# A change to a kernel

A Trainium2 kernel in raw Bass. Each change is traced through the code before it is run; then its result is given, and at the end why.

## The inputs

From the reference program:

~~~python
D_MODEL = 1024
BATCH = 1
SEQ = 256
DEPTH = 2
GRID_W = 64
CTX_LEN = 256
N_MIXERS = 2
N_GDN_LAYERS = (DEPTH + 1) // 2
N_SWA_LAYERS = DEPTH // 2
GDN_HEADS = 8
GDN_DK = D_MODEL // GDN_HEADS
GDN_DV = GDN_DK
GDN_WIDTH = GDN_HEADS * GDN_DK
GDN_CONV = 5
GDN_CHUNK = 64
GDN_IN_WIDTH = 4 * GDN_WIDTH + 4 * GDN_HEADS
SWA_Q_HEADS = 16
SWA_KV_HEADS = 4
SWA_GROUP = SWA_Q_HEADS // SWA_KV_HEADS
SWA_HEAD_DIM = D_MODEL // SWA_Q_HEADS
SWA_Q_WIDTH = SWA_Q_HEADS * SWA_HEAD_DIM
SWA_KV_WIDTH = SWA_KV_HEADS * SWA_HEAD_DIM
WINDOW = 128
ATTN_BLOCK = 128
ROPE_BASE = 10000.0
ROPE_AXIS_DIM = SWA_HEAD_DIM // 2
PEER_HEADS = 8
N_KEYS = 128
N_EXPERTS = N_KEYS * N_KEYS
PEER_TOPK = 16
PEER_D_KEY = 256
PEER_HALF = PEER_D_KEY // 2
PEER_BLOCK = 128
ADA_CHUNKS = 6
RMS_EPS = 1e-6
NEG_INF = -1e30
F32 = jnp.float32
DEPTH_2 = 1
EPS = 1e-6
ROPE_THETA = 10000.0
NEG = -1e30
M_HEADS = 4
M_DQK = 64
M_DV = 128
M_CHUNK = 64
M_CONV = 4
M_QK = M_HEADS * M_DQK
M_V = M_HEADS * M_DV
def setup_inputs(seed=0):
    out = dict(first_inputs(seed))
    for name, value in second_inputs(seed + 1).items():
        if name != "x":
            out[name + "_2"] = value
    return out
def setup_inputs(seed=0):
    import zlib
    import numpy as np
    out = dict(_drawn_inputs(seed))
    spreads = {}
    factors = {'norm1_g': 3.672,
     'gdn_norm_g': 4.63,
     'swa_sinks': 64.0,
     'norm1_w_2': 4.556,
     'm_conv_b_2': 64.0,
     'm_igate_b_2': 64.0,
     'm_out_norm_w_2': 23.82,
     'q_norm_w_2': 8.0,
     'kcmp_norm_w_2': 41.208,
     'kslc_norm_w_2': 22.202,
     'kwin_norm_w_2': 8.0,
     'cmp_k_pe_2': 50.835,
     'cmp_v_pe_2': 36.863,
     'merge_gate_b_2': 22.861,
     'norm2_w_2': 11.156,
     'ffn_conv_b_2': 22.906}
    for name, (base, spread) in spreads.items():
        noise = np.random.default_rng([zlib.crc32(name.encode()), seed]).standard_normal(out[name].shape)
        drawn = base * np.exp(spread * noise) if base else spread * noise
        out[name] = jnp.asarray(drawn.astype(out[name].dtype))
    for name, factor in factors.items():
        out[name] = (out[name] * factor).astype(out[name].dtype)
    return out
~~~

## The kernel

This version passes the check below. Parts that the changes do not touch are left out, as marked.

~~~python
from contextlib import ExitStack
import numpy as np
import concourse.bass as bass
from concourse import mybir
F32 = mybir.dt.float32
F32R = mybir.dt.float32r
U32 = mybir.dt.uint32
BF16 = mybir.dt.bfloat16
ALU = mybir.AluOpType
ACT = mybir.ActivationFunctionType
AX = mybir.AxisListType
MUL, ADD, SUB, MAX = ALU.mult, ALU.add, ALU.subtract, ALU.max
BIG = 1e30
EPS = 1e-6
RING = 3
MORE, DEEP = 3, 73
# ... lines 17 to 23 stand in the diff
        self.value = 0
        self.after = {}
class Op:
    def __init__(self, ins):
        self.ins = ins
    def then_inc(self, signal, event, by=1):
        signal.value += by
        signal.after[event] = signal.value
        if self.ins is not None:
            self.ins.then_inc(signal.handle, by)
class Queue:
# ... lines 35 to 38 left out
    def wait_ge(self, signal, event):
        if not self.real:
            return
        value = signal.after[event]
        if self.past.get(signal, 0) < value:
            self.e.wait_ge(signal.handle, value)
            self.past[signal] = value
    def drain(self):
        return Op(self.e.drain() if self.real else None)
    def dma(self, dst, src):
        return Op(self.e.dma_start(dst, src) if self.real else None)
class Vec(Queue):
    def tt(self, out, a, b, op):
        return Op(self.e.tensor_tensor(out, a, b, op) if self.real else None)
# ... lines 53 to 74 left out
    def dot(self, out, a, b, acc):
        return Op(self.e.tensor_tensor_reduce(out, a, b, 1.0, 0.0, MUL, ADD, acc) if self.real else None)
# ... lines 77 to 79 left out
    def act(self, out, a, func, bias=0.0, scale=1.0, acc=None):
        if not self.real:
            return Op(None)
        if acc is None:
            return Op(self.e.activation(out, a, func, bias=bias, scale=scale))
        return Op(self.e.activation(out, a, func, bias=bias, scale=scale, accum_out=acc))
# ... lines 86 to 88 left out
    def mm(self, out, l, r, start, stop, skip=False):
        return Op(self.e.matmul(out, l, r, start=start, stop=stop, skip_group_check=skip) if self.real else None)
# ... lines 91 to 93 left out
        self.mm(out, l[0], r[0], start, False, skip=skip)
        self.mm(out, l[0], r[1], False, False, skip=skip)
        return self.mm(out, l[1], r[0], False, stop, skip=skip)
# ... lines 97 to 106 left out
    at, out = 0, {}
# ... lines 108 to 123 left out
def plan(d):
# ... lines 125 to 137 left out
    def ada(n, q):
        src = d["ada"][256 * q:256 * q + 256, 512 * n:512 * n + 512]
        out.append((("ada", n, q), src.rearrange("(c p) n -> p c n", p=128), 1024, True))
    for n in range(4):
        for q in range(4):
            ada(n, q)
# ... lines 144 to 152 stand in the diff
        add("u", 128, (l,))
        add("v", 128, (l,))
# ... lines 155 to 168 left out
    return out
class Memory:
# ... lines 171 to 176 stand in the diff
    def alloc(self, stack, name, shape, dt=F32):
        size = 4
        for n in shape[1:]:
            size *= n
        at = self.at
        self.at = (at + size + 31) // 32 * 32
        assert self.at <= self.top, (name, self.at)
# ... lines 184 to 189 stand in the diff
    def alloc_top(self, name, shape):
# ... lines 191 to 196 stand in the diff
    def hbm(self, name, shape):
        if name not in self.scratch:
            self.scratch[name] = self.nc.dram_tensor(name, shape, F32, kind="Internal").ap()
        return self.scratch[name]
class Signals:
    def __init__(self, nc):
        self.nc = nc
        self.made = {}
    def __call__(self, name):
        if name not in self.made:
            self.made[name] = Signal(self.nc.alloc_semaphore(name))
# ... lines 208 to 211 left out
def program(nc, d):
    mem = Memory(nc)
# ... lines 214 to 220 left out
def issue(nc, d, mem, S, bank, real, ctx):
# ... lines 222 to 226 left out
    alloc = mem.alloc
    def pair(st, name, shape):
        return alloc(st, name + "h", shape, F32R), alloc(st, name + "l", shape, F32R)
    def bc(ap, shape):
        return ap.broadcast_to(shape)
    def v4(ps):
        return ps[:, :].rearrange("p (c t) -> p c t", c=4)
# ... lines 234 to 240 left out
    XT = alloc(ctx, "XT", [128, 8, 512])
# ... lines 242 to 244 left out
    mod = alloc(ctx, "mod", [128, 2, 48, 2])
    gsc = alloc(ctx, "gsc", [128, 2, 2, 8, 2])
    eps = alloc(ctx, "eps", [128, 4])
    hi = alloc(ctx, "hi", [128, AHEAD, 1024], F32R)
    lo = alloc(ctx, "lo", [128, AHEAD, 1024], F32R)
    def sm(name):
        a, w = SMALL[name]
        return small[:, a:a + w]
# ... lines 253 to 266 left out
    stream = plan(d)
    at = {t[0]: i for i, t in enumerate(stream)}
    slots = [ring[:, i, :] for i in range(RING)]
    slots += [mem.alloc_top(f"ring{i}", [128, 1024])[:, :] for i in range(MORE)]
    arrived = [S(f"arrived{i}") for i in range(RING + MORE)]
    s_hi, s_lo_dve, s_lo_pool, s_used = S("hi_ready"), S("lo_ready_dve"), S("lo_ready_pool"), S("tile_used")
    def slot(i):
        return i % (RING + MORE) if i < DEEP else i % RING
    before, pair_of, pair_before = {}, {}, {}
    inside, in_pair = {}, {}
    splits, rank = [], {}
    for i, (_, _, _, whole) in enumerate(stream):
        before[i] = inside.get(slot(i))
        inside[slot(i)] = i
        if not whole:
# ... lines 282 to 284 left out
            rank[i] = len(splits)
            splits.append(i)
# ... lines 287 to 293 stand in the diff
            if j is not None:
                if j in release:
                    sp.wait_ge(*release[j])
# ... lines 297 to 300 left out
            dst = slots[slot(i)][:, 0:w]
            if len(src.shape) == 3:
                dst = dst.rearrange("p (a b) -> p a b", a=src.shape[1])
# ... lines 304 to 313 stand in the diff
            act.wait_ge(arrived[slot(t)], t)
            if pair_before[t] is not None:
                act.wait_ge(s_used, pair_before[t])
            act.cp(hi[:, k, 0:w], slots[slot(t)][:, 0:w]).then_inc(s_hi, t)
    def lo_to(i, last=None):
        while split["lo"] < min(rank[i] + AHEAD, len(splits)):
            t = splits[split["lo"]]
            if t > i + REACH or last is not None and t > last:
                break
            split["lo"] += 1
            k, w = pair_of[t], stream[t][2]
            e = dve if lo_signal(t) is s_lo_dve else pool
            e.wait_ge(s_hi, t)
            e.tt(lo[:, k, 0:w], slots[slot(t)][:, 0:w], hi[:, k, 0:w].bitcast(F32), SUB).then_inc(lo_signal(t), t)
# ... lines 328 to 330 left out
    def proj_pe(tiles, h, a, z, ps, free, ready=None, front=1):
# ... lines 332 to 334 left out
        for c in range(8):
            cs = slice(c * 128, (c + 1) * 128)
# ... lines 337 to 344 left out
        for n in range(front, len(tiles)):
            w = tile(tiles[n])
            free(n)
            for c in range(8):
                cs = slice(c * 128, (c + 1) * 128)
# ... lines 350 to 353 left out
    def down_pe(tiles, rhs, banks):
        for n, i in enumerate(tiles):
            w = tile(i)
            r = rhs(n)
            for m in range(8):
                cs = slice(m * 128, (m + 1) * 128)
# ... lines 360 to 362 left out
    def tok_pe(name, n, steps, h, tiles, ps, free):
        c = 0
        for j, w in enumerate(steps):
            i = at[(name, j)]
            x = tile(i)
            if j == 0:
                for tt in tiles:
                    free(tt)
            for q in range(w):
                ws = (x[0][:, q * n:(q + 1) * n], x[1][:, q * n:(q + 1) * n])
                for tt in tiles:
                    ts = slice(tt * 128, (tt + 1) * 128)
# ... lines 375 to 383 stand in the diff
        ready(c)
        if c >= 2:
            act.wait_ge(s_sum, (name, c - 2))
        act.act(n_sq[c % 2][:, 0:z - a], XT[:, c, a:z], ACT.Square).then_inc(s_sq, (name, c))
    def norm_sum(name, c, a, z, b):
        pe.wait_ge(s_sq, (name, c))
        pe.mm(bank[b][:, 0:z - a], ones, n_sq[c % 2][:, 0:z - a], c == 0, c == 7).then_inc(s_sum, (name, c))
# ... lines 391 to 393 left out
    def norm_high(name, h, a, spans):
        for c in range(8):
            act.wait_ge(s_xn, (name, c))
# ... lines 397 to 405 left out
    def norm_apply(name, h, a, z, spans):
        def low(c):
# ... lines 408 to 412 left out
            op.then_inc(s_xn, (name, "low", c))
        for c in range(8):
            if c >= 3:
                dve.wait_ge(s_xn, (name, "low", c - 3))
            for lo_, hi_, scale, shift in spans:
                v = slice(lo_ - a, hi_ - a)
                op = dve.stt(n_xn[c % 3][:, v], XT[:, c, lo_:hi_], scale[:, c:c + 1], n_rs[:, v], MUL, MUL)
            op.then_inc(s_xn, (name, c))
            if c >= 1:
                low(c - 1)
        low(7)
# ... lines 424 to 430 stand in the diff
        pe.wait_ge(arrived[slot(i)], i)
        for j in range(2):
            op = pe.mm(bank[b][:, :], cond[:, 2 * q + j, :], slots[slot(i)][:, 512 * j:512 * j + 512],
                       q == 0 and j == 0, q == 3 and j == 1)
        op.then_inc(s_used, i)
    def ada_evict(n, b):
        act.wait_ge(s_used, at[("ada", n, 3)])
        if n >= 2:
            act.wait_ge(s_col, n - 2)
        act.cp(rows[n % 2][0:2, :], bank[b][0:2, :]).then_inc(s_row, n)
    def ada_turn(n, b, col):
        pe.wait_ge(s_row, n)
        for k in range(4):
            op = pe.mm(bank[b][:, col + 2 * k:col + 2 * k + 2], rows[n % 2][0:2, k * 128:(k + 1) * 128], ident[0:2, 0:2],
                       True, True)
        op.then_inc(s_col, n)
    def ada_bias(m, z, b, tag):
        dve.tt(mod[:, 0, m:z, :], bank[b][:, 0:2 * (z - m)].rearrange("p (n j) -> p n j", j=2),
               bc(sm("adab0")[:, m:z].unsqueeze(2), (128, z - m, 2)), ADD).then_inc(s_mod, tag)
    def ada_scale(l, q, tag, js=(0, 1)):
        dve.wait_ge(s_mod, tag)
        for j in js:
            op = dve.stt(gsc[:, l, q, :, j], mod[:, l, 24 * q + 8:24 * q + 16, j], 1.0, sm(f"n{q + 1}g{l}"), ADD, MUL)
        op.then_inc(s_mod, (l, q))
# ... lines 455 to 495 left out
    def gdn_project(qT, kT, vT, zT, decay, gc):
# ... lines 497 to 500 left out
        g, beta, Gc, nGc, Gl, cd, eG, bG, kd = decay
        with ExitStack() as st:
# ... lines 503 to 507 left out
            abT = inv[0]
            ab = alloc(st, "g_ab", [128, 4, 32])
# ... lines 510 to 515 stand in the diff
            qk = [qT[:, n, :] for n in range(8)] + [kT[:, n, :] for n in range(8)]
            AB, SUM = 4, 3
            ROOT = (12, 20)
            def tensor():
# ... lines 520 to 538 left out
                for n in proj_pe(w_in, h, 0, 512, lambda n: bank[n % 4], free, normed("g1"), 3):
# ... lines 540 to 563 left out
                    if n == ROOT[0]:
                        pe.wait_ge(s_gate, "Gl")
                    for k in range(2):
# ... lines 567 to 580 stand in the diff
                    act.wait_ge(s_conv, n)
                    dst = (qT, kT, vT)[n // 8][:, n % 8, :].rearrange("p (s t) -> p s t", s=2)
                    act.act(dst, acc[n % 2][:, :, :], ACT.Silu).then_inc(s_silu, n)
# ... lines 584 to 587 left out
                    act.act(sq[j % 2][:, :], qk[j], ACT.Square).then_inc(s_sq, j)
                def root(k):
                    act.wait_ge(s_norm, 8 * k + 7)
# ... lines 591 to 597 stand in the diff
                    if 1 <= n <= 24:
                        silu(n - 1)
                    if 2 <= n <= 17:
                        square(n - 2)
# ... lines 602 to 609 stand in the diff
                        act.act(ea[:, :], sm("alog"), ACT.Exp).then_inc(s_exp, "ea")
                        act.wait_ge(s_gate, "biased")
                        act.act(tx[1][:, :, :], tx[0][:, :, :], ACT.Abs).then_inc(s_exp, "abs")
# ... lines 613 to 616 left out
                    if n == AB + 7:
                        act.wait_ge(s_gate, "kd")
# ... lines 619 to 624 left out
            def vector():
                norm_apply("g1", h, 0, 512, spans)
                cw = sm("convw")
                full = (128, 4, 16)
                def conv(n):
                    p = bank[n % 4][:, :].rearrange("p (s t) -> p s t", s=2)
                    x = acc[n % 2]
                    dve.wait_ge(s_used, w_in[n])
# ... lines 633 to 636 left out
                    for q in (0, 1, 3, 4):
                        o = q - 2
                        to = slice(max(0, -o), 256 - max(0, o))
                        of = slice(max(0, o), 256 + min(0, o))
                        dve.wait_ge(s_conv, (n, before_))
# ... lines 642 to 647 stand in the diff
                def scale(j):
# ... lines 649 to 655 stand in the diff
                    if n < 24:
                        conv(n)
# ... lines 658 to 660 left out
                    if n == AB + 1:
# ... lines 662 to 664 left out
                        dve.tt(tx[0][:, :, :], ab[:, :, 0:16], bc(sm("dtb").unsqueeze(1), full), ADD).then_inc(s_gate, "biased")
                    if n == AB + 3:
                        dve.wait_ge(s_exp, "ln")
                        dve.stt(tx[0][:, :, :], tx[0][:, :, :], 0.0, tx[2][:, :, :], MAX, ADD).then_inc(s_gate, "softplus")
                        dve.wait_ge(s_gate, "softplus")
                        dve.stt(g[:, :, :], tx[0][:, :, :], -1.0, bc(ea[:, :].unsqueeze(1), full), MUL, MUL).then_inc(s_gate, "g")
                    if n == AB + 6:
# ... lines 672 to 677 left out
                        dve.tt(kd[:, :, :], Gl[:, :, :], Gc[:, :, :], SUB).then_inc(s_gate, "kd")
                    if n == AB + 8:
                        dve.wait_ge(s_exp, "eG")
                        dve.tt(bG[:, :, :], eG[:, :, :], beta[:, :, :], MUL)
                    for k in range(2):
                        if n == ROOT[k] - 1:
                            inverse(k)
# ... lines 685 to 699 stand in the diff
        g, beta, Gc, nGc, Gl, cd, eG, bG, kd = decay
        s_mm, s_copy, s_vec, s_mask = S("head_mm"), S("head_copied"), S("head_vec"), S("head_masked")
        with ExitStack() as st:
            def gk(name):
                a, w = GDNC[name]
                return gc[:, a:a + w]
# ... lines 706 to 714 stand in the diff
            cs = [slice(c * 128, (c + 1) * 128) for c in range(4)]
            def parts(hd):
# ... lines 717 to 723 stand in the diff
                    pe.tr(ps[0][:, cs[c]], kT[:, hd, cs[c]], ident)
                    op = pe.tr(ps[1][:, cs[c]], vT[:, hd, cs[c]], ident)
                op.then_inc(s_mm, (hd, "kv"))
                yield True
                for b, x in ((2, kT), (3, qT)):
                    for c in range(4):
                        op = pe.mm(ps[b][:, cs[c]], kT[:, hd, cs[c]], x[:, hd, cs[c]], True, True)
                    op.then_inc(s_mm, (hd, "kk" if b == 2 else "qk"))
                    yield True
                for dr in range(2):
                    pe.wait_ge(s_vec, (hd, "kt") if dr == 0 else (hd, "bv"))
# ... lines 735 to 737 left out
                    op.then_inc(s_mm, (hd, "decay", dr))
# ... lines 739 to 749 left out
                for s in range(1, 7):
                    for dr in range(2):
                        pe.wait_ge(s_mask, (hd, s, dr))
                        pe.wait_ge(s_vec, (hd, "XT", s - 1, dr))
                        if s > 1:
                            pe.wait_ge(s_copy, (hd, "X", s - 1, dr))
                        for c in range(4):
                            op = pe.mm(ps[dr][:, cs[c]], (D)[:, dr, c], XT_[:, dr, c], True, True)
                        op.then_inc(s_mm, (hd, "Y", s, dr))
                    yield True
                    for dr in range(2):
                        pe.wait_ge(s_copy, (hd, "Y", s, dr))
                        if s == 1:
                            pe.wait_ge(s_vec, (hd, "aq", 1))
                        for c in range(4):
                            op = pe.mm(ps[2 + dr][:, cs[c]], X[:, dr, c], DT[:, dr, c], True, True)
                        op.then_inc(s_mm, (hd, "XT", s, dr))
                    yield True
                    if s < 6:
                        for dr in range(2):
                            pe.wait_ge(s_vec, (hd, "XT", s, dr))
                            for c in range(4):
                                op = pe.tr(ps[dr][:, cs[c]], XT_[:, dr, c], ident)
# ... lines 773 to 781 stand in the diff
                for n in range(4):
                    for dr in range(2):
# ... lines 784 to 790 stand in the diff
                        op = pe.mm(b[:, 0:128], XT_[:, dr, c], bv[:, dr, c], True, n == 0)
                        if n:
                            op = pe.mm(b[:, 0:128], X[:, dr, c], D[:, :, n - 1][:, dr], False, True)
                        op.then_inc(s_mm, (hd, "vn", n, dr))
                    yield True
                    for dr in range(2):
                        c = order[dr][n]
                        pe.wait_ge(s_copy, (hd, "vn", n, dr))
# ... lines 799 to 805 stand in the diff
                        if n:
                            op = pe.mm(ps[0][:, cs[c]], D[:, :, n - 1][:, dr], qd[:, dr, c], False, False, skip=True)
# ... lines 808 to 814 stand in the diff
                for _ in range(5):
                    yield True
                for dr in range(2):
                    col = dr * 8 + hd
# ... lines 819 to 822 left out
                    op.then_inc(s_copy, (hd, "D", dr))
# ... lines 824 to 832 left out
                for s in range(1, 7):
                    for dr in range(2):
                        act.wait_ge(s_mm, (hd, "Y", s, dr))
                        if s == 1:
                            act.wait_ge(s_vec, (hd, "aq", dr))
                        act.cp(DT[:, dr], v4(ps[dr])).then_inc(s_copy, (hd, "Y", s, dr))
                    yield True
                    yield True
                    if s < 6:
                        for dr in range(2):
                            act.wait_ge(s_mm, (hd, "flip", s, dr))
                            act.cp(X[:, dr], v4(ps[dr])).then_inc(s_copy, (hd, "X", s, dr))
                        yield True
                for dr in range(2):
                    act.wait_ge(s_mm, (hd, "w", dr))
                    act.cp(X[:, dr], v4(ps[2 + dr]), scale=-1.0).then_inc(s_copy, (hd, "w", dr))
                    yield True
                for n in range(4):
                    for dr in range(2):
                        act.wait_ge(s_mm, (hd, "vn", n, dr))
                        act.cp(vn[:, n % 2, dr], ps[1 + dr][:, 0:128]).then_inc(s_copy, (hd, "vn", n, dr))
# ... lines 854 to 860 stand in the diff
                    if hd >= 2:
                        dve.wait_ge(s_mm, (hd - 2, "o", 3, 1))
                    dve.tt(D[:, dr], v4(ps[dr]), bc(gk(m1).unsqueeze(1), full), ADD)
                    dve.tt(DT[:, dr], v4(ps[dr]), bc(gk(m2).unsqueeze(1), full), SUB).then_inc(s_vec, (hd, "DT", dr))
                def strict(dr):
                    col = dr * 8 + hd
                    dve.wait_ge(s_copy, (hd, "D", dr))
                    dve.wait_ge(s_mm, (hd, "kk"))
                    for c in range(4):
                        op = dve.stt(LM[:, dr, c], ps[2][:, cs[c]], beta[:, c, col:col + 1], D[:, dr, c], MUL, MUL)
                    op.then_inc(s_vec, (hd, "LM", dr))
                def queries(dr):
                    dve.wait_ge(s_copy, (hd, "decayed", dr))
                    dve.wait_ge(s_mm, (hd, "qk"))
                    dve.tt(aq[:, dr], v4(ps[3]), DT[:, dr], MUL).then_inc(s_vec, (hd, "aq", dr))
                    dve.wait_ge(s_copy, (hd, "eG", dr))
                    dve.tt(qd[:, dr], qd[:, dr], qT[:, hd, :].rearrange("p (c t) -> p c t", c=4), MUL).then_inc(s_vec, (hd, "qd", dr))
                def first(dr):
# ... lines 879 to 887 left out
                for dr in range(2):
                    col = dr * 8 + hd
# ... lines 890 to 912 left out
                for s in range(1, 7):
                    yield True
                    for dr in range(2):
                        dve.wait_ge(s_mm, (hd, "XT", s, dr))
                        dve.tt(XT_[:, dr], XT_[:, dr], v4(ps[2 + dr]), SUB).then_inc(s_vec, (hd, "XT", s, dr))
# ... lines 918 to 930 stand in the diff
                        for dr in range(2):
                            c = order[dr][n]
                            col = dr * 8 + hd
                            b = ps[3 if dr == 0 else 1]
                            dve.wait_ge(s_mm, (hd, "S", n, dr))
                            if n == 0:
                                op = dve.cp(D[:, :, n][:, dr], b[:, 0:128])
                            else:
                                dve.wait_ge(s_vec, (hd, "S", n - 1, dr))
                                op = dve.stt(D[:, :, n][:, dr], D[:, :, n - 1][:, dr], cd[:, c, col:col + 1],
                                             b[:, 0:128], MUL, ADD)
                            op.then_inc(s_vec, (hd, "S", n, dr))
                    yield True
# ... lines 944 to 954 stand in the diff
                    yield True
                    yield True
# ... lines 957 to 960 left out
                for s in range(2, 7):
                    yield True
                    for dr in range(2):
                        pool.wait_ge(s_mm, (hd, "Y", s - 1, dr))
# ... lines 965 to 982 left out
    def gdn_norms(st, name, srcs, scales, then=None, finish=()):
# ... lines 984 to 1027 left out
    def gdn_out(O, zT):
        s_oh, s_ol, s_add = S("gdn_out_hi"), S("gdn_out_lo"), S("gdn_added")
        first = at[("gdn_out", 0)]
        with ExitStack() as st:
# ... lines 1032 to 1037 left out
            def low(n):
# ... lines 1039 to 1046 left out
            g0, g1 = mods(0, 0, 0)[2], mods(0, 0, 1)[2]
# ... lines 1048 to 1106 left out
    def peer_up(l, nt, name, h, A, G, R, ga, groups):
        s_keys, s_q, s_score, s_top = S("keys_loaded"), S("query_copied"), S("score_sum"), S("routed")
        s_pick, s_exp, s_turn = S("picked"), S("gate_exp"), S("route_turned")
        s_both, s_mm, s_put = S("gate_columns"), S("gates_product"), S("gates_put")
# ... lines 1111 to 1119 left out
        first = scr(8192)
# ... lines 1121 to 1147 left out
        wq = [at[("wq", l, i)] for i in range(16)]
# ... lines 1149 to 1157 left out
        last = max(i for i in behind if behind[i])
        assert sum(len(x) for x in behind.values()) == n_groups
        fetch = min(last + 4, 126)
        def tensor():
# ... lines 1162 to 1185 left out
            for i in range(128):
# ... lines 1187 to 1192 left out
                for c in range(8):
                    cs = slice(c * 128, (c + 1) * 128)
# ... lines 1195 to 1354 left out
        def low():
# ... lines 1356 to 1363 left out
    def peer_down(l, nt, name, Ag, Gg, av, halves, groups, then, late):
        s_act, s_res = S("expert_act"), S("expert_added")
        after, b_sum = then
# ... lines 1367 to 1373 left out
        def tensor():
            for i in range(128):
# ... lines 1376 to 1378 left out
                for m in range(8):
                    if i == 0 and 4 <= m // per:
                        pe.wait_ge(S("expert_gelu"), (name, 120 + m // per))
                    cs = slice(m * 128, (m + 1) * 128)
# ... lines 1383 to 1431 left out
    def ada_late(st):
        s_load = [S(f"late_loaded{i}") for i in range(4)]
        s_row, s_silu, s_dot = S("late_cond_loaded"), S("late_cond"), S("late_dot")
        row = alloc(st, "late_row", [128, 2, 1024])
        tiles = [alloc(st, f"late_w{i}", [128, 1024]) for i in range(4)]
        rest = [alloc(st, f"late_out{i}", [128, 512])[:, :].bitcast(BF16) for i in range(2)]
        dots = alloc(st, "late_dots", [128, 80])
# ... lines 1439 to 1443 left out
        def load(i):
            if i == 0:
                act.dma(row[:, :, :], d["crow"]).then_inc(s_row, 0, 16)
            if i == 4:
                act.wait_ge(s_row, 0)
                act.act(row[:, :, :], row[:, :, :], ACT.Silu).then_inc(s_silu, 0)
            if i % 2 == 0 and i < 112:
# ... lines 1451 to 1457 stand in the diff
                if k == 0:
                    dve.wait_ge(s_silu, 0)
                dve.wait_ge(s_load[k % 4], k)
                for j, col in enumerate(used[k]):
                    if col >= 2:
                        dve.wait_ge(s_dot, col - 2)
                    dve.dot(rest[col % 2], tiles[k % 4][:, :], row[:, j, :], dots[:, col:col + 1]).then_inc(s_dot, col)
            if i == 118:
                dve.wait_ge(s_dot, 79)
                dve.tt(mod[:, 0, 40:48, :], dots[:, 0:16].rearrange("p (m j) -> p m j", j=2),
                       bc(sm("adab0")[:, 40:48].unsqueeze(2), (128, 8, 2)), ADD)
                dve.tt(mod[:, 1, 0:16, :], dots[:, 16:48].rearrange("p (m j) -> p m j", j=2),
                       bc(sm("adab1")[:, 0:16].unsqueeze(2), (128, 16, 2)), ADD)
                dve.tt(mod[:, 1, 16:48, 0], dots[:, 48:80], sm("adab1")[:, 16:48], ADD).then_inc(s_mod, "late")
                ada_scale(1, 0, "late")
                ada_scale(1, 1, "late", (0,))
        return load, dot
    def swa():
        s_load, s_raw, s_rot, s_sin = S("swa_constants"), S("swa_copied"), S("swa_rotated"), S("swa_swapped")
        s_qk, s_vec, s_exp, s_add = S("swa_mm"), S("swa_vec"), S("swa_act"), S("swa_added")
        first = at[("swa_in", 0)]
        out = at[("swa_out", 0)]
        W = 5
# ... lines 1481 to 1680 left out
    def hybrid():
        with ExitStack() as st:
            c_ = alloc(st, "b_c", [128, NNSAC])
            s_load = S("nsa_constants")
# ... lines 1685 to 1720 left out
    def hybrid_project(st, h, t, bk):
        s_out, s_conv, s_silu = S("hybrid_copied"), S("hybrid_conv"), S("hybrid_silu")
        s_sq, s_mm, s_vec = S("heads_square"), S("heads_mm"), S("heads_vec")
# ... lines 1724 to 1735 left out
        cs, ec = t["cs"], t["ec"]
        s_load = S("nsa_constants")
        four = (128, 2, 4)
        tiles = [at[("w_in2", n)] for n in HYBRID_FIRST]
# ... lines 1740 to 1963 left out
    def attend(st, h, t, bk, hmp, on):
        s_mem = S("memory_vec")
        s_qk, s_vec, s_act = S("attend_mm"), S("attend_vec"), S("attend_act")
        s_out, s_gates = S("gates_copied"), S("sparse_act")
        mqk, mv, vsw, hm, mo, cs, ec = (t[n] for n in ("mqk", "mv", "vsw", "hm", "mo", "cs", "ec"))
        nq, ks, kw, kcm, vcm, gates = (t[n] for n in ("nq", "ks", "kw", "kcm", "vcm", "gates"))
        W = 6
# ... lines 1971 to 2021 left out
        def memory_dve(hd):
            u = hd
            z = mst[:, hd]
            D, s = sc[u % W][:, 0:384], sc[u % W][:, 384:768]
# ... lines 2026 to 2073 left out
        def memory_act(hd):
            u = hd
            z = mst[:, hd]
            D, out = sc[u % W][:, 0:384], bank[6 + u % 2]
# ... lines 2078 to 2233 left out
    def merge(t, hmp, on):
        s_y, s_yh, s_add = S("merged"), S("merged_hi"), S("merge_added")
        s_vec, s_act = S("attend_vec"), S("attend_act")
        gm = t["gm"]
        with ExitStack() as st:
# ... lines 2239 to 2244 left out
            def tensor():
# ... lines 2246 to 2249 left out
                def row(n):
# ... lines 2251 to 2272 left out
            def vector():
# ... lines 2274 to 2279 left out
                def low(m):
# ... lines 2281 to 2297 left out
    def mlp():
# ... lines 2299 to 2302 left out
        with ExitStack() as st:
# ... lines 2304 to 2351 left out
            def vector():
# ... lines 2353 to 2359 left out
                def low(n):
# ... lines 2361 to 2400 left out
def constants():
# ... lines 2402 to 2404 left out
    cst = {"ident": np.eye(128), "ones": np.ones((128, 128)), "bones": (part // 64 == free // 64) * 1.0,
           "iota": np.tile(i, (128, 1)) * 1.0, "hot": np.tile(np.arange(15) == 7, (128, 1)) * 1.0}
# ... lines 2407 to 2447 left out
def layout(x):
# ... lines 2449 to 2485 left out
    pick2 = np.concatenate([np.concatenate([nh[c], nh[4 + c]]) for c in range(4)])
    fm = np.concatenate([w2[:, 0:512], w2[:, 1024:1536], w2[:, 1544:2056][:, pick2], w2[:, 2056:2184],
                         w2[:, 2184:2312], w2[:, 2312:2440], w2[:, 2568:2696], w2[:, 2848:4896]], 1)
    tok = np.concatenate([w2[:, 2440:2568], w2[:, 2696:2824], w2[:, 1536:1544], w2[:, 2824:2848]], 1)
    cst, gd, swc, nsc = constants()
    def w1(w):
# ... lines 2492 to 2499 stand in the diff
        "keys": a["peer_sub_keys"].reshape(2, 16, 128, 128).transpose(0, 3, 1, 2).reshape(2, 128, 2048),
        "u": a["peer_u"].reshape(2, 128, 128, 8, 128).transpose(0, 1, 4, 3, 2).reshape(2, 128, 128, 1024),
        "v": a["peer_v"].reshape(2, 128, 128, 1024),
        "swa_in": up(np.concatenate([sw[:, pick], sw[:, 1024:1280]], 1)), "swa_v": sw[:, 1280:1536],
# ... lines 2504 to 2523 left out
~~~

## The check

Each version is built for the chip and then run in the instruction-level simulator with its race detector on. The run must end, and the outputs must be finite and agree with the reference within bounds. A version can fail by a data race, a semaphore race, a deadlock, NaN or inf, wrong values, a read of memory that it has not written, or a refusal by the build. The simulator fills memory that was never written with NaN and refuses most reads of bytes that still belong to an earlier tile.

## Change 1, to the kernel above

~~~diff
--- before.py
+++ after.py
@@ -17,7 +17,7 @@
 AHEAD = 3
 REACH = 4
 HYBRID_FIRST = (12, 13, 8, 9, 10, 11, 14, 15, 0, 1, 2, 3)
-ADA_BEHIND = ((), (0,), (1,), (2, 3))
+ADA_BEHIND = range(4, 28)
 class Signal:
     def __init__(self, handle):
         self.handle = handle
@@ -144,9 +144,9 @@
     out.append((("gdn_ab",), d["gdn_ab"].rearrange("(c p) n -> p c n", p=128), 256, True))
     for n in range(32):
         add("gdn_in", 32, order=[n])
-        if 4 <= n < 28:
-            for q in ADA_BEHIND[n % 4]:
-                ada(4 + (n - 4) // 4, q)
+        if n in ADA_BEHIND:
+            k = n - ADA_BEHIND[0]
+            out.append((("adat", k), d["adat"][k], 1024, True))
     add("gdn_out", 8)
     def peer(l):
         add("wq", 16, (l,))
@@ -171,6 +171,7 @@
     def __init__(self, nc):
         self.nc = nc
         self.scratch = {}
+        self.offset = {}
         self.free_top()
         self.at = (nc.sbuf_base + 63) // 64 * 64
         self.made = {}
@@ -184,6 +185,7 @@
         stack.callback(self.back, at)
         if name not in self.made:
             self.made[name] = self.nc.alloc_sbuf_tensor_at(name, list(shape), dt, offset=at)
+            self.offset[name] = at
         return self.made[name]
     def back(self, at):
         self.at = at
@@ -191,6 +193,10 @@
         self.top -= 4 * shape[1]
         if name not in self.made:
             self.made[name] = self.nc.alloc_sbuf_tensor_at(name, list(shape), F32, offset=self.top)
+        return self.made[name]
+    def over(self, name, shape, first):
+        if name not in self.made:
+            self.made[name] = self.nc.alloc_sbuf_tensor_at(name, list(shape), F32, offset=self.offset[first])
         return self.made[name]
     def free_top(self):
         self.top = self.nc.sbuf_usable_end // 64 * 64
@@ -287,7 +293,7 @@
     def whole(i):
         return stream[i][3]
     def lo_signal(i):
-        return s_lo_pool if stream[i][0][0] in ("wq", "u") else s_lo_dve
+        return s_lo_pool if stream[i][0][0] in ("gdn_in", "wq", "u") else s_lo_dve
     def sync():
         for i, (_, src, w, _) in enumerate(stream):
             j = before[i]
@@ -304,10 +310,10 @@
             sp.dma(dst, src).then_inc(arrived[slot(i)], i, 16)
     release = {}
     split = {"hi": 0, "lo": 0}
-    def hi_to(i):
+    def hi_to(i, last=None):
         while split["hi"] < min(rank[i] + AHEAD, len(splits)):
             t = splits[split["hi"]]
-            if t > i + REACH:
+            if t > i + REACH or last is not None and t > last:
                 break
             split["hi"] += 1
             k, w = pair_of[t], stream[t][2]
@@ -375,9 +381,11 @@
                     op = pe.mm3(ps(tt)[:, 0:n], (h[0][:, c + q, ts], h[1][:, c + q, ts]), ws, c + q == 0, c + q == 7)
             op.then_inc(s_used, i)
             c += w
-    n_sq = [alloc(ctx, f"n_sq{i}", [128, 512]) for i in range(2)]
+    n_sq2 = alloc(ctx, "n_sq", [128, 1024])
+    n_sq = [n_sq2[:, 512 * i:512 * i + 512] for i in range(2)]
     n_rs = alloc(ctx, "n_rs", [128, 512])
-    n_xn = [alloc(ctx, f"n_xn{i}", [128, 512]) for i in range(3)]
+    n_xn3 = alloc(ctx, "n_xn", [128, 1536])
+    n_xn = [n_xn3[:, 512 * i:512 * i + 512] for i in range(3)]
     s_sq, s_sum, s_rs = S("norm_square"), S("norm_sum"), S("norm_scale")
     s_xn, s_hh = S("norm_scaled"), S("norm_hi")
     def norm_square(name, c, a, z, ready):
@@ -424,7 +432,8 @@
     def normed(name):
         return lambda c: pe.wait_ge(s_xn, (name, "low", c))
     s_cond, s_row, s_col, s_mod = S("cond_ready"), S("ada_row"), S("ada_column"), S("ada_params")
-    cond = mem.alloc_top("cond", [128, 1024])[:, :].rearrange("p (c j) -> p c j", c=8)
+    cond_ = mem.alloc_top("cond", [128, 1024])
+    cond = cond_[:, :].rearrange("p (c j) -> p c j", c=8)
     rows = n_xn[0:2]
     def ada_pe(n, q, b):
         i = at[("ada", n, q)]
@@ -510,6 +519,10 @@
             wab = pair(st, "g_wab", [128, 8, 32])
             tx = [alloc(st, f"g_t{i}", [128, 4, 16]) for i in range(3)]
             ea = alloc(st, "g_ea", [128, 16])
+            dots = alloc(st, "g_dots", [128, 48])
+            row = (n_sq2[:, :], n_xn3[:, 0:1024])
+            rest = [cond_[:, 512 * j:512 * j + 512].bitcast(BF16) for j in range(2)]
+            s_row2, s_rows, s_dot = S("cond_rows_loaded"), S("cond_rows"), S("ada_dot")
             w_in = [at[("gdn_in", n)] for n in range(32)]
             i_ab = at[("gdn_ab",)]
             raw_ab = slots[slot(i_ab)][:, 0:256].rearrange("p (c n) -> p c n", n=32)
@@ -567,14 +580,6 @@
                         if n - ROOT[k] in range(4):
                             spread(8 * k + 2 * (n - ROOT[k]))
                             spread(8 * k + 2 * (n - ROOT[k]) + 1)
-                    m = 4 + (n - 4) // 4
-                    if 4 <= n < 28:
-                        for q in ADA_BEHIND[n % 4]:
-                            if q == 0 and m > 4:
-                                pe.wait_ge(s_mod, ("block", m - 1))
-                            ada_pe(m, q, 4)
-                    if 8 <= n <= 28 and n % 4 == 0:
-                        ada_turn(m - 1, 4, 0)
             def scalar():
                 norm_high("g1", h, 0, spans)
                 def silu(n):
@@ -591,7 +596,7 @@
                     scale, bias = ((128.0, eps[:, 1:2]), (1.0, eps[:, 0:1]))[k]
                     act.act(inv[k][0:8, :], bank[5][0:8, :], ACT.Sqrt, bias=bias[0:8], scale=scale).then_inc(s_sq, ("root", k))
                 for n in range(32):
-                    hi_to(w_in[n])
+                    hi_to(w_in[n], w_in[31])
                     if n == 1:
                         act.wait_ge(arrived[slot(i_ab)], i_ab)
                         act.cp(wab[0][:, :, :], raw_ab).then_inc(s_wab, 0)
@@ -602,8 +607,15 @@
                     if n >= 24:
                         act.wait_ge(s_used, w_in[n])
                         act.act(zT[:, n - 24, :], bank[n % 4][:, :], ACT.Silu).then_inc(s_silu, ("z", n))
-                    if 8 <= n <= 28 and n % 4 == 0:
-                        ada_evict(3 + (n - 4) // 4, 4)
+                    if n == 1:
+                        act.wait_ge(s_xn, ("g1", "low", 7))
+                        for j in range(2):
+                            act.dma(row[j], d["crow"][:, j, :]).then_inc(s_row2, j, 16)
+                    if n == 3:
+                        act.wait_ge(s_row2, 1)
+                        for j in range(2):
+                            op = act.act(row[j], row[j], ACT.Silu)
+                        op.then_inc(s_rows, 0)
                     if n == AB + 2:
                         act.wait_ge(s_gate, "ab")
                         act.act(beta[:, :, :], ab[:, :, 16:32], ACT.Sigmoid).then_inc(s_exp, "beta")
@@ -642,6 +654,15 @@
                         dve.stt(x[:, :, to], p[:, :, of], cw[:, 5 * n + q:5 * n + q + 1], x[:, :, to], MUL,
                                 ADD).then_inc(s_conv, (n, q) if q < 4 else n)
                         before_ = q
+                def dot(k):
+                    i = at[("adat", k)]
+                    dve.wait_ge(s_rows, 0)
+                    dve.wait_ge(arrived[slot(i)], i)
+                    for j in range(2):
+                        if k:
+                            dve.wait_ge(s_dot, (k - 1, j))
+                        col = 2 * k + j
+                        dve.dot(rest[j], slots[slot(i)], row[j], dots[:, col:col + 1]).then_inc(s_dot, (k, j))
                 def inverse(k):
                     dve.wait_ge(s_sq, ("root", k))
                     dve.rcp(inv[k][0:8, :], inv[k][0:8, :]).then_inc(s_inv, ("inverse", k))
@@ -649,7 +670,7 @@
                     dve.wait_ge(s_norm, ("spread", j))
                     dve.tt(qk[j], qk[j], bank[6 + j % 2][:, :], MUL).then_inc(s_inv, j)
                 for n in range(32):
-                    lo_to(w_in[n])
+                    lo_to(w_in[n], w_in[31])
                     if n == 1:
                         dve.wait_ge(s_wab, 0)
                         dve.tt(wab[1][:, :, :], raw_ab, wab[0][:, :, :].bitcast(F32), SUB).then_inc(s_gate, "wab")
@@ -685,15 +706,18 @@
                         if n - ROOT[k] in range(4):
                             scale(8 * k + 2 * (n - ROOT[k]))
                             scale(8 * k + 2 * (n - ROOT[k]) + 1)
-                    if 8 <= n <= 28 and n % 4 == 0:
-                        m = 3 + (n - 4) // 4
-                        dve.wait_ge(s_col, m)
-                        ada_bias(4 * m, 4 * m + 4, 4, ("block", m))
-                ada_scale(0, 1, ("block", 9))
+                    if n - 1 in ADA_BEHIND:
+                        dot(n - 1 - ADA_BEHIND[0])
+                dve.wait_ge(s_dot, (23, 1))
+                dve.tt(mod[:, 0, 16:40, :], dots[:, :].rearrange("p (n j) -> p n j", j=2),
+                       bc(sm("adab0")[:, 16:40].unsqueeze(2), (128, 24, 2)), ADD).then_inc(s_mod, "dots")
+                ada_scale(0, 1, "dots")
             tensor()
             scalar()
             vector()
             release[i_ab] = (s_gate, "wab")
+            for k in range(24):
+                release[at[("adat", k)]] = (s_dot, (k, 1))
             meet("gdn_in")
     def gdn_heads(qT, kT, vT, decay, gc):
         O = vT
@@ -706,9 +730,11 @@
             for e in (dve, pool):
                 e.wait_ge(S("gdn_constants"), 0)
             sets = []
+            kdec = mem.over("g_kd", [128, 4, 2, 4, 128], "hi")
             for w in range(2):
                 B = [alloc(st, f"g_b{w}{i}", [128, 2, 4, 128]) for i in range(8)]
-                sets.append((B, v4(n_sq[w]), n_xn[w][:, :].rearrange("p (n d t) -> p n d t", n=2, d=2)))
+                B += [kdec[:, 2 * w], kdec[:, 2 * w + 1]]
+                sets.append((B, n_sq[w].rearrange("p (c t) -> p c t", c=4), n_xn[w].rearrange("p (n d t) -> p n d t", n=2, d=2)))
             full = (128, 4, 128)
             order = ((2, 3, 0, 1), (3, 2, 1, 0))
             tri = ("triF", "triB")
@@ -717,7 +743,7 @@
                 B, kt, vn = sets[hd % 2]
                 return (*B, kt, vn, bank[4 * (hd % 2):4 * (hd % 2) + 4])
             def tensor(hd):
-                D, DT, LM, X, XT_, bv, aq, qd, kt, vn, ps = parts(hd)
+                D, DT, LM, X, XT_, bv, aq, qd, kb, kl, kt, vn, ps = parts(hd)
                 if hd >= 2:
                     pe.wait_ge(s_vec, (hd - 2, "out"))
                 for c in range(4):
@@ -773,9 +799,10 @@
                             op.then_inc(s_mm, (hd, "flip", s, dr))
                         yield True
                 for dr in range(2):
-                    pe.wait_ge(s_vec, (hd, "kbg", dr))
+                    pe.wait_ge(s_mask, (hd, "kb", dr))
+                    pe.wait_ge(s_vec, (hd, "XT", 6, dr))
                     for c in range(4):
-                        op = pe.mm(ps[2 + dr][:, cs[c]], LM[:, dr, c], XT_[:, dr, c], True, True)
+                        op = pe.mm(ps[2 + dr][:, cs[c]], kb[:, dr, c], XT_[:, dr, c], True, True)
                     op.then_inc(s_mm, (hd, "w", dr))
                     yield True
                 first = True
@@ -784,7 +811,7 @@
                         c = order[dr][n]
                         if n == 0:
                             pe.wait_ge(s_copy, (hd, "w", dr))
-                            pe.wait_ge(s_vec, (hd, "kd", 1))
+                            pe.wait_ge(s_mask, (hd, "kl", 1))
                         else:
                             pe.wait_ge(s_vec, (hd, "S", n - 1, 1))
                         b = ps[1 + dr]
@@ -799,7 +826,7 @@
                         if n < 3:
                             if dr == 1:
                                 pe.wait_ge(s_copy, (hd, "vn", n, 0))
-                            pe.mm(ps[3 if dr == 0 else 1][:, 0:128], DT[:, dr, c], vn[:, n % 2, dr], True,
+                            pe.mm(ps[3 if dr == 0 else 1][:, 0:128], kl[:, dr, c], vn[:, n % 2, dr], True,
                                   True).then_inc(s_mm, (hd, "S", n, dr))
                         op = pe.mm(ps[0][:, cs[c]], vn[:, n % 2, dr], aq[:, dr, c], first, False, skip=True)
                         first = False
@@ -808,7 +835,7 @@
                         op.then_inc(s_mm, (hd, "o", n, dr))
                     yield True
             def scalar(hd):
-                D, DT, LM, X, XT_, bv, aq, qd, kt, vn, ps = parts(hd)
+                D, DT, LM, X, XT_, bv, aq, qd, kb, kl, kt, vn, ps = parts(hd)
                 def eg(dr):
                     act.wait_ge(s_vec, (hd, "DT", dr))
                     act.act(qd[:, dr], v4(ps[dr]), ACT.Exp).then_inc(s_copy, (hd, "eG", dr))
@@ -854,7 +881,7 @@
                     yield True
                     yield True
             def vector(hd):
-                D, DT, LM, X, XT_, bv, aq, qd, kt, vn, ps = parts(hd)
+                D, DT, LM, X, XT_, bv, aq, qd, kb, kl, kt, vn, ps = parts(hd)
                 def decays(dr):
                     dve.wait_ge(s_mm, (hd, "decay", dr))
                     m1, m2 = ("U", "L") if dr == 0 else ("L", "U")
@@ -918,13 +945,8 @@
                     yield True
                     if s < 6:
                         yield True
-                for dr in range(2):
-                    col = dr * 8 + hd
-                    dve.wait_ge(s_vec, (hd, "XT", 6, 1))
-                    dve.wait_ge(s_mask, (hd, 6, 1))
-                    dve.tt(LM[:, dr], kt[:, :, :], bc(bG[:, :, col:col + 1], full), MUL).then_inc(s_vec, (hd, "kbg", dr))
-                    dve.tt(DT[:, dr], kt[:, :, :], bc(kd[:, :, col:col + 1], full), MUL).then_inc(s_vec, (hd, "kd", dr))
-                    yield True
+                yield True
+                yield True
                 for n in range(4):
                     yield True
                     if n < 3:
@@ -944,11 +966,19 @@
                 dve.wait_ge(s_mm, (hd, "o", 3, 1))
                 dve.cp(O[:, hd, :], ps[0][:, :]).then_inc(s_vec, (hd, "out"))
             def masks(hd):
-                D, DT, LM, X, XT_, bv, aq, qd, kt, vn, ps = parts(hd)
+                D, DT, LM, X, XT_, bv, aq, qd, kb, kl, kt, vn, ps = parts(hd)
                 def level(s, dr):
                     pool.tt(D[:, dr], LM[:, dr], bc(gk(f"m{dr}{s}").unsqueeze(1), full), MUL).then_inc(s_mask, (hd, s, dr))
-                for _ in range(7):
-                    yield True
+                for _ in range(3):
+                    yield True
+                pool.wait_ge(s_vec, (hd, "kt"))
+                if hd >= 2:
+                    pool.wait_ge(s_mm, (hd - 2, "o", 3, 1))
+                for x, decays, name in ((kb, bG, "kb"), (kl, kd, "kl")):
+                    for dr in range(2):
+                        col = dr * 8 + hd
+                        pool.tt(x[:, dr], kt[:, :, :], bc(decays[:, :, col:col + 1], full), MUL).then_inc(s_mask, (hd, name, dr))
+                        yield True
                 for dr in range(2):
                     pool.wait_ge(s_vec, (hd, "LM", dr))
                     level(0, dr)
@@ -1451,7 +1481,7 @@
                 k = i // 2
                 if k >= 4:
                     act.wait_ge(s_dot, used[k - 4][-1])
-                act.dma(tiles[k % 4][:, :], d["adat"][k]).then_inc(s_load[k % 4], k, 16)
+                act.dma(tiles[k % 4][:, :], d["adat"][24 + k]).then_inc(s_load[k % 4], k, 16)
         def dot(i):
             if i % 2 == 0 and 6 <= i < 118:
                 k = (i - 6) // 2
@@ -2492,8 +2522,8 @@
         return w.reshape(4, 4, 128, 256).transpose(0, 2, 1, 3).reshape(4, 128, 1024)
     out = {
         "small": small, "cst": cst, "gdnc": gd, "swac": swc, "nsac": nsc, "xT": xt,
-        "ada": a["ada_w"][0][:, 0:5120],
-        "adat": np.concatenate([a["ada_w"][0].T[5120:6144], a["ada_w"][1].T]).reshape(56, 128, 1024),
+        "ada": a["ada_w"][0][:, 0:2048],
+        "adat": np.concatenate([a["ada_w"][0].T[2048:6144], a["ada_w"][1].T]).reshape(80, 128, 1024),
         "crow": np.broadcast_to(np.stack([a["c"][0], a["c_ctx"]])[None], (128, 2, 1024)),
         "gdn_in": up(win[:, 0:4096]), "gdn_ab": win[:, 4096:4128], "gdn_out": up(a["gdn_w_out"][0]),
         "wq": np.stack([up(a["peer_w_query"][l]) for l in range(2)]),
~~~

### Trace

1. Hunks in order.
 - `ADA_BEHIND = range(4, 28)`; 24 `("adat", k)` tiles replace 24 `ada` tiles.
 - `Memory.offset` and `over` are added.
 - `lo_signal` moves `gdn_in` to the pool.
 - `hi_to` gains `last`.
 - `n_sq` and `n_xn` become slices of `n_sq2` and `n_xn3`; `cond_` is named.
 - `gdn_project` gets `g_dots`, `row`, `rest` and the semaphores `s_row2`, `s_rows`, `s_dot`. The PE's ada work on bank 4 goes, with its evict, turn and bias; `dot(k)` on DVE replaces it.
 - `gdn_heads`: `kdec` lies over `hi`; `kb` and `kl` are made on the pool; DVE's `kbg` and `kd` go.
 - Late tiles become `adat[24 + k]`; the host layout changes.

2. Stream length. Is DEEP=73 still right? Before: 16 + 1 + 32 + 24 (six groups of four). After: 16 + 1 + 32 + 24 = 73. So `gdn_out` still starts at index 73, in the three-slot ring.

3. Indices. `ada_w[0].T[2048:6144]` is 32 blocks of 128 and layer 1 is 48, together 80. Block k holds columns 2048+128k, which is mod index 16+k. `dots` column 2k+j rearranges to `mod[:, 0, 16:40, j]`. Late block 24+k starts at 2048+3072=5120, as before. `ada` now needs n<4, columns 0:2048. `ada_scale(0, 1, "dots")` reads 32:40, inside the span.

4. Rows. `row[0]` is `n_sq2[:, :]`, `row[1]` is `n_xn3[:, 0:1024]`, both [128,1024]. Can the DMA overwrite norm data? ACT waits `s_xn ("g1", "low", 7)`. DVE's norm products come after the sums that read `n_sq`, and the low parts are the last use of `n_xn`; the body of `low(c)` is left out. The initial `rows` use belongs to the earlier ada blocks. Both DMAs raise `s_row2`, to 16 and then 32; the only wait is for 32, so it means both have landed. Two Silus run in place in FIFO order and the second raises `s_rows`. The definition of `sq` is left out, so whether it shares these bytes cannot be read.

5. `dot(k)`. It waits `s_rows` and `arrived[slot(i)]`, and per j the previous write to `rest[j]` through `s_dot (k-1, j)`. Operands: fp32 [128,1024] twice, a bf16 output of 1024 elements (512 fp32 words bitcast), fp32 accumulator `dots[:, col:col+1]`. The late code uses the same form. Is `cond_` still being read by the PE? Its readers are now blocks 0..3 only; `ada_evict` waits `s_used`, `ada_turn` waits `s_row` and raises `s_col`, which precedes the bias that makes the norm's parameters. In the loop k=0 runs at n=5, k=23 at n=28; `s_dot (23, 1)` precedes the bias add into `mod`.

6. Ring cycle. Around n the stream is w[n], a[n-4], w[n+1], a[n-3], w[n+2]. ACT at n reaches w[n+2] (REACH 4), so a[n-3] must have been loaded; six slots back is a[n-6], released by DVE's dot at iteration n-1. Does DVE at n-1 need ACT at n? conv(n-1) needs silu(n-3), issued by ACT at n-2, and PE tile w[n-1], whose hi was split by ACT at n-3. Special waits: at n=12 DVE waits "eG", tied to ACT near n=11, which needs dot at 10. At n=6, a[3] needs a[0], released at n=5; that dot needs `s_rows` from ACT's n=3. `release` is filled for all 24. No cycle in the printed lines; ACT's "ln" and root placement is left out.

7. The pool's lo. `pool.wait_ge(s_hi, t)` follows ACT's wait on `s_used` of `pair_before`, so the old lo is free. The pool queue does not wait on DVE there. `s_lo_pool` gets gdn_in, then wq and u, all from one engine in queue order, so its values stay monotonic. `tile` and the slot release use `lo_signal`, as far as printed.

8. `kdec` size: 4*2*4*128 floats = 16384 bytes; `hi` is 12288 and `lo`, allocated next, another 12288. It covers hi and lo's pair 0, with 4096 of lo's bytes used. Does anything split tiles during heads? `hi_to(w_in[n], w_in[31])` and the same for lo stop at the last gdn_in tile. The pool's first write waits `s_vec (0, "kt")`, behind PE's kv in the heads and so behind PE's last gdn_in matmul. The later refill by gdn_out sits behind left-out lines.

9. Unpacking: eight B plus two, then kt, vn, ps make 13 names, matching the new lists. In the pool loop `decays[:, :, col:col+1]` broadcasts to (128,4,128) and the output `x[:, dr]` is [128,4,128], all in SBUF, legal for the pool. bG was written by DVE without an increment; DVE's "kt" is a later op on that queue, so the wait covers bG and kd.

10. Removed waits. DVE's `s_mask (hd, 6, 1)` guarded LM and D. PE's Y for s=6 waits `s_mask (hd, 6, dr)` before the S matmuls, and DVE's copy into D waits `s_mm S`. For hd+2, DVE's new writes follow `s_mm (hd, "o", 3, 1)`, later than the same PE waits. PE's w now waits `XT 6 dr`, covering its own read of XT_ and bank `ps[2 + dr]`. At n=0 vn dr=0 writes ps[1], whose Y copy preceded XT 6; vn dr=1 writes ps[2] after copy ("w", 0). S dr=0 writes ps[3] after copy ("w", 1), which PE took in vn dr=1.

11. Reuse of kt, kb and kl at hd+2. Kt: PE's vn waits `kl 1`, which follows all four pool reads; "out" on DVE waits o. Kb and kl: the pool waits o of hd-2, after PE's last kl read. Could that wait block the pool's masks for hd-1? PE itself waits (hd-2, "out") before issuing hd's kv, and pool masks already issued serve hd-1's earlier steps. Yields: 3+4=7 as before; DVE's two are kept. The step at which DVE emits kt is left out, but PE needs it by its step 3.

12. Space: `g_dots` adds 192 bytes; `kdec` adds none.

13. Forecast: no fault is found. The riskiest access is the pool writing kb and kl over `hi` and `lo`; the `last` bound in `hi_to`/`lo_to` and the pool's wait on "kt" close its start. Residual doubt rests on left-out lines, chiefly `sq` and the refill of `hi` in gdn_out. It should pass.

Verdict before the run: it passes the check (chance of passing: 77 in 100).

### Result

The version passed the check.

## Why change 1 passed

A near version read memory that it had not written, or went out of bounds:

~~~text
RuntimeError: Attempt to read data for sbuf tensor hi_56 (id: 13) accessed memory that's potentially conflicting with
  - g_kd_87 (line 199, 
~~~

From that version to this one:

~~~diff
--- before.py
+++ after.py
@@ -311,8 +311,8 @@
     release = {}
     split = {"hi": 0, "lo": 0}
-    def hi_to(i):
+    def hi_to(i, last=None):
         while split["hi"] < min(rank[i] + AHEAD, len(splits)):
             t = splits[split["hi"]]
-            if t > i + REACH:
+            if t > i + REACH or last is not None and t > last:
                 break
             split["hi"] += 1
@@ -597,5 +597,5 @@
                     act.act(inv[k][0:8, :], bank[5][0:8, :], ACT.Sqrt, bias=bias[0:8], scale=scale).then_inc(s_sq, ("root", k))
                 for n in range(32):
-                    hi_to(w_in[n])
+                    hi_to(w_in[n], w_in[31])
                     if n == 1:
                         act.wait_ge(arrived[slot(i_ab)], i_ab)
@@ -671,5 +671,5 @@
                     dve.tt(qk[j], qk[j], bank[6 + j % 2][:, :], MUL).then_inc(s_inv, j)
                 for n in range(32):
-                    lo_to(w_in[n])
+                    lo_to(w_in[n], w_in[31])
                     if n == 1:
                         dve.wait_ge(s_wab, 0)
~~~

The riskiest place is `kdec = mem.over("g_kd", [128, 4, 2, 4, 128], "hi")`. Its 16384 bytes per partition cover all 12288 of `hi` and, if `lo` follows directly as the allocation order suggests, 4096 of `lo`.

`w_in[31]` is stream index 72 and `gdn_out` begins at 73. Without a bound, `hi_to(w_in[31])` allows splits up to `rank[i] + AHEAD`, that is, tile 31 and the next two split tiles. `t > i + REACH` stops only beyond 76. So `gdn_out` tiles 0 and 1 are split into `hi` before the heads run.

The pool then writes `kb` and `kl` over them, and a later read of `hi` finds `g_kd` bytes. The message says this: a read of `hi_56` conflicts with `g_kd_87`. It does not name the reader; likely it is the PE in `gdn_out`.

`hi_to(w_in[n], w_in[31])`, its twin `lo_to(w_in[n], w_in[31])` and the test `t > last` leave those splits until after the heads. The old kernel could split early because nothing lay over `hi`.

The rule comes from the message and the code: data prepared ahead must not sit in bytes that a later tile takes before the data is read.

The trace in hindsight. The forecast was right. Step 8 decided it: it sized the overlay at 16384 bytes against 12288 and found that the splits stop at the last gdn_in tile. It did not work out which tiles the bound holds back: at index 72 they are `gdn_out` 0 and 1, the two that `AHEAD` of 3 would have admitted.

The recount agrees: 73 stream tiles before `gdn_out`, 80 `adat` blocks, 3+4=7 yields, 192 bytes for `g_dots`.

Steps 4, 6, 7, 8 and 11 left points to lines not printed: `sq`, ACT's "ln" and root placement, `tile`, the refill in `gdn_out`, and where DVE makes kt. The pass settles these for the simulator only; the chip was not run.

To carry over. When a new tile is laid over a staging buffer that is filled ahead of use, count how far the look-ahead runs at the last trip of the loop before it. Check that nothing staged for a later phase is already in those bytes.
